# A change to a kernel

A Trainium2 kernel in raw Bass. Each change is traced through the code before it is run; then its result is given, and at the end why.

## The inputs

From the reference program:

~~~python
D_MODEL = 1024
BATCH = 1
SEQ = 1024
DEPTH = 1
CONV_DIM = D_MODEL
CONV_KERNEL = 31
POOL_DIM = D_MODEL
POOL_WINDOWS = (2, 4, 8, 16)
N_POOL_GROUPS = len(POOL_WINDOWS)
POOL_GROUP_DIM = POOL_DIM // N_POOL_GROUPS
POOL_OUT_GROUP_DIM = D_MODEL // N_POOL_GROUPS
D_FF = 2816
FFN_KERNEL = 3
IN_COLS = 2 * CONV_DIM + POOL_DIM + 2 * D_MODEL
EPS = 1e-6
kernel_name = "hybrid_gated_conformer_pool_block"
_drawn_inputs = setup_inputs
def setup_inputs(seed: int = 0) -> dict:
    key = jax.random.key(seed)
    ks = jax.random.split(key, 20)
    f32 = jnp.float32
    nrm = lambda k, shape: jax.random.normal(k, shape, f32)
    L, D = DEPTH, D_MODEL
    return {
        "x": nrm(ks[0], (BATCH, SEQ, D)),
        "w_in": nrm(ks[1], (L, D, IN_COLS)) * D ** -0.5,
        "b_in": nrm(ks[2], (L, IN_COLS)) * 0.02,
        "conv_dw_w": nrm(ks[3], (L, CONV_KERNEL, CONV_DIM)) * CONV_KERNEL ** -0.5,
        "conv_dw_b": nrm(ks[4], (L, CONV_DIM)) * 0.02,
        "conv_ln_g": 1.0 + 0.05 * nrm(ks[5], (L, CONV_DIM)),
        "conv_ln_b": 0.02 * nrm(ks[6], (L, CONV_DIM)),
        "conv_w_out": nrm(ks[7], (L, CONV_DIM, D)) * CONV_DIM ** -0.5,
        "pool_w": nrm(ks[8], (L, N_POOL_GROUPS, POOL_GROUP_DIM, POOL_OUT_GROUP_DIM)) * POOL_GROUP_DIM ** -0.5,
        "pool_scale": 1.0 + 0.05 * nrm(ks[9], (L, D)),
        "mix_w_out": nrm(ks[10], (L, D, D)) * D ** -0.5,
        "norm_mix": 1.0 + 0.05 * nrm(ks[11], (L, D)),
        "ffn_w_up": nrm(ks[12], (L, D, 2 * D_FF)) * D ** -0.5,
        "ffn_dw_w": nrm(ks[13], (L, FFN_KERNEL, 2 * D_FF)) * FFN_KERNEL ** -0.5,
        "ffn_dw_b": nrm(ks[14], (L, 2 * D_FF)) * 0.02,
        "ffn_w_down": nrm(ks[15], (L, D_FF, D)) * D_FF ** -0.5,
        "norm_ffn": 1.0 + 0.05 * nrm(ks[16], (L, D)),
        "norm_final": 1.0 + 0.05 * nrm(ks[17], (D,)),
    }
def setup_inputs(seed=0):
    import zlib
    import numpy as np
    out = dict(_drawn_inputs(seed))
    spreads = {}
    factors = {'b_in': 6.445,
     'conv_dw_b': 4.413,
     'conv_ln_g': 2.858,
     'conv_ln_b': 8.0,
     'ffn_dw_b': 4.066,
     'pool_scale': 3.492,
     'norm_ffn': 2.711}
    for name, (base, spread) in spreads.items():
        noise = np.random.default_rng([zlib.crc32(name.encode()), seed]).standard_normal(out[name].shape)
        drawn = base * np.exp(spread * noise) if base else spread * noise
        out[name] = __import__('jax').numpy.asarray(drawn.astype(out[name].dtype))
    for name, factor in factors.items():
        out[name] = (out[name] * factor).astype(out[name].dtype)
    return out
~~~

## The kernel

This version passes the check below. Parts that the changes do not touch are left out, as marked.

~~~python
EPS = 1e-6
P = 128
SEQ = 1024
HALF = SEQ // 2
DM = 1024
KT = DM // P
TAPS = 31
PAD = TAPS - 1
WINDOWS = (2, 4, 8, 16)
NG = len(WINDOWS)
WPAD = max(WINDOWS)
D_FF = 2816
FT = D_FF // P
CH = 8 * P
CHUNK_PAIRS = 2
# ... lines 16 to 23 stand in the diff
NPAR = _n
START = tuple((x[0], int(x[1])) for x in (
# ... lines 26 to 30 left out
CHUNK, TURN = {}, {}
# ... lines 32 to 35 left out
        TURN[_kind, _i] = sum(2 if k == "m" else 1 for k, _ in TURN)
N_PAIRS, T_PAIRS = CHUNK["a", PAIR0] - 2 * PAIR0, TURN["a", PAIR0] - 2 * PAIR0
N_OUT = 5 * KT
N_MIX = N_OUT + KT
N_FFN = N_MIX + KT
UPC = 2 * CHUNK_PAIRS
DNC = 2
# ... lines 43 to 49 stand in the diff
    import concourse.bass as bass
    from concourse import mybir
    from contextlib import ExitStack
    f32, f32r = mybir.dt.float32, mybir.dt.float32r
# ... lines 54 to 59 stand in the diff
            return ctx.enter_context(nc.sbuf_tensor(name, [P, cols], dt))
        def two_views(name_f32, name_f32r, cols):
# ... lines 62 to 64 left out
        def sem(name):
            return ctx.enter_context(nc.semaphore(name))
        def sems(*names):
            return [sem(n) for n in names]
        TS = KT * SEQ
        h_hi, h_lo = sb("h_hi", TS, f32r), sb("h_lo", TS, f32r)
        res = sb("res", TS)
        cv, cv_r = two_views("cv", "cv_r", TS)
        ga, ga_r = two_views("ga", "ga_r", TS)
        raw = sb("raw", 2 * CH)
        w_hi, w_lo = sb("w_hi", 2 * CH, f32r), sb("w_lo", 2 * CH, f32r)
# ... lines 76 to 84 stand in the diff
        def bank(n, a=0, b=HALF):
            return ps[:, n * HALF + a:n * HALF + b]
        def tile(t, i, a=0, b=SEQ):
            return t[:, bass.ds(i * SEQ + a, b - a)]
        def span(h):
            return h * HALF, (h + 1) * HALF
        def par1(name, i):
            return par[:, bass.ds(i + _cols[name], 1)]
        csum = tmp[:, 2 * GLW:2 * GLW + SEQ]
        sgb = tmp[:, 2 * GLW + SEQ:2 * GLW + 2 * SEQ]
# ... lines 95 to 110 stand in the diff
        pw_raw = res[:, 4 * SEQ:6 * SEQ]
        pp_hi = [ga_r[:, i * SEQ:(i + 1) * SEQ] for i in range(2)]
        pp_lo = [ga_r[:, (2 + i) * SEQ:(3 + i) * SEQ] for i in range(2)]
# ... lines 114 to 141 stand in the diff
                eng.wait_ge(s, v)
        def out_of(turn):
            return 2 * turn + 2
        @block.sync
        def _(sp):
            x_s, x_d = res[:, :].rearrange("p (k n) -> p k n", k=KT), xT.rearrange("(k p) n -> p k n", p=P)
            for h in range(2):
                for q in range(2):
# ... lines 150 to 158 stand in the diff
                    sp.dma_start(raw[:, s * CH:(s + 1) * CH],
                                 wstream[bass.ds((2 * i + s) * P, P), :]).then_inc(raw_loaded[s], 16)
            o_d = outT.rearrange("(k p) n -> p k n", p=P)
# ... lines 162 to 178 stand in the diff
                pool.sem_inc(split_go, 1)
                r, hi, lo = (t[:, s * CH:(s + 1) * CH] for t in (raw, w_hi, w_lo))
                pool.tensor_scalar(hi, r, 1.0, 0.0, ALU.mult, ALU.add).then_inc(w_hi_done, 1)
                pool.wait_ge(w_hi_done, n + 1)
                pool.tensor_tensor(lo, r, hi.bitcast(f32), ALU.subtract).then_inc(w_split, 1)
            def beside(what, i):
# ... lines 185 to 202 left out
                if what == "w":
# ... lines 204 to 206 left out
                    pool.tensor_scalar(pw_hi[i % 2], r, 1.0, 0.0, ALU.mult, ALU.add).then_inc(pw_hi_done, 1)
                    pool.wait_ge(pw_hi_done, i + 1)
                    pool.tensor_tensor(pw_lo[i % 2], r, pw_hi[i % 2].bitcast(f32), ALU.subtract).then_inc(pw_lo_done, 1)
# ... lines 210 to 263 stand in the diff
                    act.wait_ge(*((s1_half, turn + 1) if h == 0 else (second, second_val)))
                    hold(turn)
# ... lines 266 to 275 left out
                read_out(turn, w_used, n + 1, tile(cv, c), ACT.Sigmoid, bias=par1("b_in", KT + c))
            def gate_a(c, turn, n):
                read_out(turn, w_used, n + 1, tile(ga, c), ACT.Sigmoid, bias=par1("b_in", 3 * KT + c))
            def gate_b(c, turn, n):
                wait(act, gb_done, c)
                if isinstance(c, int) and c == 0:
                    act.wait_ge(p_mean, 2 * NG)
                read_out(turn, w_used, n + 1, sgb, ACT.Sigmoid, bias=par1("b_in", 4 * KT + c))
# ... lines 284 to 293 left out
                    read_out(turn + m, pool_mm, 2 * g + m + 1, tile(res, 2 * g + m), ACT.Copy, scale=par1("scale", 2 * g + m))
# ... lines 295 to 305 left out
            def gate_pair(c):
                gate_a(c, 2 * c + T_PAIRS, 2 * c + N_PAIRS)
                gate_b(c, 2 * c + T_PAIRS + 1, 2 * c + N_PAIRS + 1)
            with act.Fori(PAIR0, MEAN_AT) as c:
                gate_pair(c)
            def ln_squares(c0, c1):
                for c in range(c0, c1):
                    act.wait_ge(ln["d"], c + 1)
                    wait(act, ln["sum"], c - 1)
                    act.activation(sq[c % 2], tile(cv, c), ACT.Square).then_inc(ln["sq"], 1)
            ln_squares(0, 4)
# ... lines 317 to 333 stand in the diff
            with act.Fori(0, KT // 2) as i:
                for j in range(2):
                    act.wait_ge(co_m, 2 * i + j + 1)
                    act.activation(tile(cv_r, 2 * i + j), tile(res, 2 * i + j), ACT.Copy).then_inc(co_hi, 1)
# ... lines 338 to 351 stand in the diff
                    act.activation(tile(h_hi, k, *span(h)), nt[k % 4], ACT.Copy).then_inc(n2[h]["hi"], 1)
            def up(p, s, gs, n, dn_need):
# ... lines 354 to 360 left out
                act.activation(acc_b[s], slot(2 * s + 1), ACT.Identity, bias=par1("ffn_b", p + FT), scale=par1("ffn_w", (p + FT) * 3 + 2)).then_inc(f_accb, 1)
                act.wait_ge(f_g, p + 1)
# ... lines 363 to 369 stand in the diff
                n = N_FFN + UPC + 12 * i
# ... lines 371 to 375 left out
            with act.Fori(1, STEPS // 2) as i:
# ... lines 377 to 432 stand in the diff
            for t in px + pst:
                dve.memset(t[:, 0:WPAD], 0.0).then_inc(pads, 1)
            dve.wait_ge(pads, 7)
            def conv(c, between=(), at=None):
                base = c * (TAPS - 1)
# ... lines 438 to 445 left out
                        dve.tensor_scalar(acc, glu(c, t), w, par1("conv_b", c), ALU.mult, ALU.add).then_inc(conv_tap, 1)
# ... lines 447 to 460 left out
            def pool_mean(g):
                w = WINDOWS[g]
                for j in range(2):
                    dve.wait_ge(s1_out, out_of(TURN["p", 2 * g + j]))
                    src, d, n = px[j], 1, 0
                    while d < w:
                        added(dve.tensor_tensor(pst[n][:, WPAD:], src[:, WPAD:], src[:, WPAD - d:WPAD - d + SEQ], ALU.add))
                        src, d, n = pst[n], 2 * d, 1 - n
# ... lines 469 to 475 left out
            for c in range(2, 5):
                pool_mean(c - 1)
# ... lines 478 to 487 stand in the diff
                if k == 0:
                    dve.tensor_copy(csum, sq[0]).then_inc(summed, 1)
                else:
                    dve.tensor_tensor(csum, csum, sq[k % 2], ALU.add).then_inc(summed, 1)
            for c in range(KT):
                centre(c)
# ... lines 494 to 504 stand in the diff
                    dve.tensor_tensor(tile(h_lo, c, *span(h)), tile(cv, c, *span(h)), tile(h_hi, c, *span(h)).bitcast(f32),
                                      ALU.subtract).then_inc(z_lo, 1)
            dve.wait_ge(s1_out, out_of(TURN["a", KT - 1]))
            dve.wait_ge(gb_done, KT)
            with dve.Fori(0, KT // 2) as i:
                for j in range(2):
# ... lines 511 to 513 left out
                    dve.wait_ge(co_a, m + 1)
                    dve.tensor_tensor(tile(res, m), tile(ga, m), tile(res, m), ALU.add).then_inc(co_m, 1)
# ... lines 516 to 535 stand in the diff
                    dve.wait_ge(started, p + 1)
                    for d, s_done in ((1, first_tap), (2, done)):
# ... lines 538 to 546 left out
            def down(q, n):
                for m in range(KT):
                    if m % 4 == 3:
                        dve.wait_ge(w_used, n + m // 4 + 1)
                    else:
# ... lines 552 to 558 stand in the diff
                n = N_FFN + UPC + 12 * i
# ... lines 560 to 569 left out
            def last_add(h, m):
                dve.wait_ge(x2_mm, h * KT + m + 1)
                t = tile(res, m, *span(h))
# ... lines 573 to 597 stand in the diff
            def three(out, a_hi, a_lo, b_hi, b_lo, start, stop):
# ... lines 599 to 601 left out
            def half_tile(s, out, h, mov_hi, mov_lo, ready=None):
                for k in range(KT):
                    if ready:
                        pe.wait_ge(*ready(h, k))
                    c = s * CH + k * P
# ... lines 607 to 643 stand in the diff
                    wait(pe, s1_out, 2 * turn + h - 1)
                    last = half_tile(s, slot(1, *span(h)), h, h_hi, h_lo)
# ... lines 646 to 668 left out
            def gate_pairs(c0, c1):
                with pe.Fori(c0, c1) as c:
# ... lines 671 to 708 stand in the diff
                    if dn is not None:
                        pe.wait_ge(dn_ev, dn + 2 * s + j)
                    project(n + j, j, 2 * s + j, h_hi, h_lo)
            def down(q, n, gs):
                pe.wait_ge(f_lo, 2 * q + 2)
                for m in range(KT):
# ... lines 715 to 720 left out
                    for h in range(2):
                        last = down_half(slot(m % 4, *span(h)), m, h, gs)
                    last.then_inc(w_used if m % 4 == 3 else dn_mm, 1)
            def down_half(out, m, h, gs):
                for k in range(2):
                    c = (m // 4) * CH + ((m % 4) * 2 + k) * P
                    last = three(out, w_hi[:, c:c + P], w_lo[:, c:c + P],
# ... lines 728 to 734 stand in the diff
                for s in range(2):
                    up(4 * i + 2 + s, s, n + 2 * s, None if isinstance(i, int) else 16 * i - 3)
# ... lines 737 to 742 left out
                ffn(i)
# ... lines 744 to 759 stand in the diff
                    if m % 4 == 0:
                        pe.wait_ge(w_split, n + m // 4 + 1)
# ... lines 762 to 772 stand in the diff
        k, n = w.shape
# ... lines 774 to 786 left out
    def per_channel(v):
        return v.reshape(-1, P).T
    edge = np.zeros((NG, WPAD), np.float32)
# ... lines 790 to 799 stand in the diff
    pw = np.ascontiguousarray(pool_w[0].reshape(NG, 2, P, 2, P).transpose(2, 0, 1, 3, 4).reshape(P, 2 * CH))
# ... lines 801 to 814 left out
~~~

## The check

Each version is built for the chip and then run in the instruction-level simulator with its race detector on. The run must end, and the outputs must be finite and agree with the reference within bounds. A version can fail by a data race, a semaphore race, a deadlock, NaN or inf, wrong values, a read of memory that it has not written, or a refusal by the build. The simulator fills memory that was never written with NaN and refuses most reads of bytes that still belong to an earlier tile.

## Change 1, to the kernel above

~~~diff
--- before.py
+++ after.py
@@ -16,8 +16,8 @@
 STEPS = FT // CHUNK_PAIRS
 _cols = {}
 _n = 0
-for _name, _w in (("b_in", 5 * KT), ("conv_w", KT * TAPS), ("conv_b", KT), ("ln_g", KT), ("ln_b", KT),
-                  ("scale", KT), ("norm_mix", KT), ("norm_ffn", KT), ("norm_final", KT),
+for _name, _w in (("norm_mix", KT), ("b_in", 5 * KT), ("conv_w", KT * TAPS), ("conv_b", KT), ("ln_g", KT),
+                  ("ln_b", KT), ("scale", KT), ("norm_ffn", KT), ("norm_final", KT),
                   ("ffn_w", 2 * FT * 3), ("ffn_b", 2 * FT), ("edge", NG * WPAD)):
     _cols[_name] = _n
     _n += _w
@@ -43,7 +43,7 @@
 NCHUNKS = N_FFN + STEPS * (UPC + DNC)
 BESIDE = {2: ["glu0"], 4: ["w0", "w1"], 5: ["glu1"], 8: ["lo0", "cs0"], 9: ["glu2"], 12: ["lo1", "cs1", "w2"],
           13: ["glu3"], 16: ["lo2", "cs2", "w3"], 17: ["glu4"], 20: ["cs3"], 21: ["lo3"], 22: ["glu5", "gb0"],
-          23: ["gb1"], 25: ["glu6", "cs4"], 28: ["cs5"], 29: ["glu7"], 32: ["cs6"], 35: ["cs7"]}
+          23: ["gb1"], 25: ["glu6", "cs4"], 28: ["cs5"], 29: ["glu7"], 32: ["cs6"]}
 for _c in range(PAIR0, KT):
     BESIDE.setdefault(N_PAIRS + 2 * _c + 3, []).append(f"gb{_c}")
 def build(nc, xT, wstream, pool_w, params, outT):
@@ -54,6 +54,7 @@
     ACT = mybir.ActivationFunctionType
     ALU = mybir.AluOpType
     MEAN_AT = 5
+    LAST_SQUARES = 2
     ctx = ExitStack()
     with ctx:
         def sb(name, cols, dt=f32):
@@ -76,9 +77,8 @@
         GLW = PAD + SEQ + 2
         tmp = sb("tmp", 2 * GLW + 2 * SEQ + WPAD)
         par = sb("par", NPAR)
-        ones = sb("ones", P)
-        ident = sb("ident", P)
-        small = sb("small", 64)
+        eps = sb("eps", 1)
+        mean_w = sb("mean_w", P)
         ps = ctx.enter_context(nc.psum_tensor("ps", [P, 4 * SEQ], f32))
         def slot(n, a=0, b=SEQ):
             return ps[:, n * SEQ + a:n * SEQ + b]
@@ -95,16 +95,16 @@
         def glu(c, a, n=SEQ):
             return tmp[:, bass.ds((c % 2) * GLW + a, n)]
         sq = [tmp[:, i * GLW:i * GLW + SEQ] for i in range(2)]
-        diag = tmp[:, 0:SEQ]
         acc_a = [tmp[:, i * SEQ:(i + 1) * SEQ] for i in range(2)]
         acc_b = [tmp[:, (2 + i) * SEQ:(3 + i) * SEQ] for i in range(2)]
+        n2_rinv = [tmp[:, h * GLW + HALF:h * GLW + SEQ] for h in range(2)]
         nt = [tmp[:, 2 * GLW + i * HALF:2 * GLW + (i + 1) * HALF] for i in range(4)]
-        n1_sq = [tmp[:, i * HALF:(i + 1) * HALF] for i in range(KT)]
+        n1_sq = [[t[:, i * HALF:(i + 1) * HALF] for i in range(KT)] for t in (tmp, cv)]
         n1_nt = [cv[:, (8 + i) * HALF:(9 + i) * HALF] for i in range(4)]
-        n1_diag = cv[:, 12 * HALF:13 * HALF]
+        n1_rinv = [cv[:, (12 + h) * HALF:(13 + h) * HALF] for h in range(2)]
         nf_sq = [tmp[:, i * HALF:(i + 1) * HALF] for i in range(2)]
         nf_sum = tmp[:, 2 * HALF:3 * HALF]
-        nf_diag = tmp[:, 3 * HALF:4 * HALF]
+        nf_rinv = [tmp[:, (3 + h) * HALF:(4 + h) * HALF] for h in range(2)]
         XW = WPAD + SEQ
         px = [cv[:, 6 * SEQ:6 * SEQ + XW], ga[:, 6 * SEQ:6 * SEQ + XW]]
         pst = [tmp[:, 2 * GLW + SEQ:2 * GLW + SEQ + XW], res[:, 6 * SEQ:6 * SEQ + XW]]
@@ -114,28 +114,28 @@
         GW = 4 * P
         pw_hi = [ga_r[:, (4 + i) * SEQ:(4 + i) * SEQ + GW] for i in range(2)]
         pw_lo = [ga_r[:, (4 + i) * SEQ + GW:(4 + i) * SEQ + 2 * GW] for i in range(2)]
-        par_loaded, pw_loaded, out_stored = sems("par_loaded", "pw_loaded", "out_stored")
+        gain_loaded, par_loaded, pw_loaded, out_stored = sems("gain_loaded", "par_loaded", "pw_loaded", "out_stored")
         xre_loaded = sem("xre_loaded")
         x_loaded = [[sem(f"x_loaded{h}{q}") for q in range(2)] for h in range(2)]
         raw_loaded = [sem(f"raw_loaded{s}") for s in range(2)]
         split_go, w_hi_done, w_split, w_used = sems("split_go", "w_hi_done", "w_split", "w_used")
         consts, act_go = sems("consts", "act_go")
         s1_half, s1_out, pool_mm = sems("s1_half", "s1_out", "pool_mm")
-        n1 = [{n: sem(f"n1_{h}_{n}") for n in ("sq_a", "sq_v", "sum", "ss", "std", "rinv", "diag", "bc", "val", "hi", "lo")} for h in range(2)]
+        n1 = [{n: sem(f"n1_{h}_{n}") for n in ("sq_a", "sq_v", "sum", "var", "std", "rinv", "val", "hi", "lo_v", "lo_p")} for h in range(2)]
         pads, sums, pw_hi_done, pw_lo_done, p_mean, p_hi, p_lo = sems(
             "pads", "sums", "pw_hi_done", "pw_lo_done", "p_mean", "p_hi", "p_lo")
         val_out, glu_done, conv_tap, conv_last, cv_done, cs_done, gb_done = sems(
             "val_out", "glu_done", "conv_tap", "conv_last", "cv_done", "cs_done", "gb_done")
-        ln = {n: sem("ln_" + n) for n in ("mean", "d", "sq", "sum", "ss", "std", "rinv", "diag", "bc", "n", "z")}
+        ln = {n: sem("ln_" + n) for n in ("mean", "d", "sq", "sum", "var", "std", "rinv", "n", "z")}
         z_hi, z_lo = sems("z_hi", "z_lo")
         co_a, co_m, co_hi, co_lo = sems("co_a", "co_m", "co_hi", "co_lo")
-        x1_done = sem("x1_done")
+        x1_done, mix_half = sems("x1_done", "mix_half")
         n2_sq, n2_sum = sems("n2_sq", "n2_sum")
-        n2 = [{n: sem(f"n2_{h}_{n}") for n in ("ss", "std", "rinv", "diag", "bc", "val", "hi", "lo")} for h in range(2)]
+        n2 = [{n: sem(f"n2_{h}_{n}") for n in ("var", "std", "rinv", "val", "hi", "lo_v", "lo_p")} for h in range(2)]
         f_acca, f_accb, f_ca1, f_ca, f_cb1, f_cb, f_gelu, f_g, f_hi, f_lo, dn_mm, dn_ev = sems(
             "f_acca", "f_accb", "f_ca1", "f_ca", "f_cb1", "f_cb", "f_gelu", "f_g", "f_hi", "f_lo", "dn_mm", "dn_ev")
-        x2_mm, x2_done = sems("x2_mm", "x2_done")
-        nf = [{n: sem(f"nf_{h}_{n}") for n in ("zero", "sq", "sum", "ss", "std", "rinv", "diag", "bc", "out")} for h in range(2)]
+        x2_mm, x2_done, last_gain, last_out = sems("x2_mm", "x2_done", "last_gain", "last_out")
+        nf = [{n: sem(f"nf_{h}_{n}") for n in ("sq", "sum", "var", "std", "rinv", "out")} for h in range(2)]
         block = ctx.enter_context(nc.Block())
         def wait(eng, s, v):
             if not (isinstance(v, int) and v <= 0):
@@ -150,9 +150,10 @@
                     k, (a, b) = slice(4 * q, 4 * q + 4), span(h)
                     sp.dma_start(x_s[:, k, a:b], x_d[:, k, a:b]).then_inc(x_loaded[h][q], 16)
                 if h == 0:
-                    sp.dma_start(par[:, :], params).then_inc(par_loaded, 16)
+                    sp.dma_start(par[:, 0:KT], params[:, 0:KT]).then_inc(gain_loaded, 16)
                     for s in range(2):
                         sp.dma_start(raw[:, s * CH:(s + 1) * CH], wstream[s * P:(s + 1) * P, :]).then_inc(raw_loaded[s], 16)
+            sp.dma_start(par[:, KT:], params[:, KT:]).then_inc(par_loaded, 16)
             with sp.Fori(1, NCHUNKS // 2) as i:
                 for s in range(2):
                     sp.wait_ge(w_split, 2 * i + s - 1)
@@ -162,17 +163,16 @@
             for h in range(2):
                 for q in range(4):
                     k, (a, b) = slice(2 * q, 2 * q + 2), span(h)
-                    sp.wait_ge(nf[h]["out"], 2 * (q + 1))
+                    if h and q == 3:
+                        sp.wait_ge(last_out, 2)
+                    else:
+                        sp.wait_ge(nf[h]["out"], 2 * (q + 1))
                     sp.dma_start(o_d[:, k, a:b], x_s[:, k, a:b]).then_inc(out_stored, 16)
             sp.wait_ge(out_stored, 128)
         @block.gpsimd
         def _(pool):
-            pool.memset(ones[:, :], 1.0).then_inc(consts, 1)
-            pool.memset(small[:, 60:61], EPS).then_inc(consts, 1)
-            pool.memset(ident[:, :], 0.0).then_inc(consts, 1)
-            pool.wait_ge(consts, 3)
-            pool.affine_select(out=ident[:, :], in_=ident[:, :], compare_op=ALU.not_equal, fill=1.0,
-                               base=0, pattern=[[-1, P]], channel_multiplier=1).then_inc(consts, 1)
+            pool.memset(mean_w[:, :], 1.0 / DM).then_inc(consts, 1)
+            pool.memset(eps[:, :], EPS).then_inc(consts, 1)
             def split(n, s, i):
                 pool.wait_ge(raw_loaded[s], 16 * (i + 1))
                 wait(pool, w_used, n - 1)
@@ -210,54 +210,74 @@
             LOOSE = max(BESIDE) // 2 + 1
             for n in range(2):
                 split(n, n, 0)
-            for k in range(1, KT):
-                pool.wait_ge(n1[1]["sq_a"], k + 1)
+            def low_halves(z, h, bufs):
+                for k in range(1, KT, 2):
+                    pool.wait_ge(z["hi"], k + 1)
+                    pool.tensor_tensor(tile(h_lo, k, *span(h)), bufs[k % 4], tile(h_hi, k, *span(h)).bitcast(f32),
+                                       ALU.subtract).then_inc(z["lo_p"], 1)
+            pool.wait_ge(n1[1]["sq_a"], 1)
+            for k in range(1, KT - LAST_SQUARES):
                 if k > 1:
                     pool.wait_ge(n1[1]["sum"], k - 1)
-                pool.tensor_tensor(n1_sq[0], n1_sq[0], n1_sq[k], ALU.add).then_inc(n1[1]["sum"], 1)
+                pool.wait_ge(n1[1]["sq_a"], k + 1)
+                pool.tensor_tensor(n1_sq[1][0], n1_sq[1][0], n1_sq[1][k], ALU.add).then_inc(n1[1]["sum"], 1)
+            low_halves(n1[1], 1, n1_nt)
             for n in range(2, 2 * LOOSE):
                 split(n, n % 2, n // 2)
                 for x in BESIDE.get(n, ()):
                     beside(x[:-1], int(x[-1]))
-            with pool.Fori(LOOSE, NCHUNKS // 2) as i:
-                for s in range(2):
-                    split(2 * i + s, s, i)
-            for h in range(2):
-                for m in range(KT):
+            def splits(i0, i1):
+                with pool.Fori(i0, i1) as i:
+                    for s in range(2):
+                        split(2 * i + s, s, i)
+            splits(LOOSE, N_FFN // 2 + 1)
+            for h in range(2):
+                low_halves(n2[h], h, nt)
+            splits(N_FFN // 2 + 1, NCHUNKS // 2)
+            for h in range(2):
+                n = KT - LAST_SQUARES * h
+                for m in range(1, n):
                     pool.wait_ge(nf[h]["sq"], m + 1)
-                    if m:
-                        pool.wait_ge(nf[h]["sum"], m)
-                    else:
-                        pool.wait_ge(nf[h]["zero"], 1)
-                    pool.tensor_tensor(nf_sum, nf_sum, nf_sq[m % 2], ALU.add).then_inc(nf[h]["sum"], 1)
+                    if m > 1:
+                        pool.wait_ge(nf[h]["sum"], m - 1)
+                    elif h:
+                        pool.wait_ge(nf[0]["var"], 1)
+                    pool.tensor_tensor(nf_sum, nf_sq[0] if m == 1 else nf_sum, nf_sq[m % 2], ALU.add).then_inc(nf[h]["sum"], 1)
+            pool.wait_ge(nf[1]["sq"], KT)
+            last = [tile(res, k, *span(1)) for k in range(KT - 2, KT)]
+            for j in range(2):
+                pool.tensor_scalar(last[j], last[j], par1("norm_final", KT - 2 + j), None, ALU.mult).then_inc(last_gain, 1)
+            pool.wait_ge(nf[1]["rinv"], 1)
+            for j in range(2):
+                pool.wait_ge(last_gain, j + 1)
+                pool.tensor_tensor(last[j], last[j], nf_rinv[1], ALU.mult).then_inc(last_out, 1)
         @block.scalar
         def _(act):
-            eps = small[:, 60:61]
+            def deviation(z, dst, var, halves=1):
+                act.wait_ge(z["var"], halves)
+                act.activation(dst, var, ACT.Sqrt, bias=eps[:, :]).then_inc(z["std"], 1)
             def square1(h, k):
                 act.wait_ge(x_loaded[h][k // 4], 16)
-                if h:
-                    act.wait_ge(n1[0]["ss"], 1)
-                act.activation(n1_sq[k], tile(res, k, *span(h)), ACT.Square).then_inc(n1[h]["sq_a"], 1)
-            def deviation1(h):
-                act.wait_ge(n1[h]["ss"], 1)
-                act.activation(small[:, 8 * h:8 * h + 4], bank(4 + 2 * h, 0, 4), ACT.Sqrt, bias=eps, scale=1.0 / DM).then_inc(n1[h]["std"], 1)
+                act.activation(n1_sq[h][k], tile(res, k, *span(h)), ACT.Square).then_inc(n1[h]["sq_a"], 1)
             def high1(h, k):
                 act.wait_ge(n1[h]["val"], k + 1)
                 act.activation(tile(h_hi, k, *span(h)), n1_nt[k % 4], ACT.Copy).then_inc(n1[h]["hi"], 1)
-            act.wait_ge(consts, 4)
             for k in range(0, KT, 2):
                 square1(0, k)
-            deviation1(0)
+            act.wait_ge(consts, 2)
+            deviation(n1[0], n1_rinv[0], bank(4))
             for k in range(KT):
                 high1(0, k)
                 square1(1, k)
-            deviation1(1)
+            deviation(n1[1], n1_rinv[1], bank(6))
             for k in range(KT):
                 high1(1, k)
             def hold(i):
                 if not isinstance(i, int):
                     act.sem_inc(act_go, 1)
-            act.wait_ge(n1[1]["lo"], KT)
+            act.wait_ge(n1[1]["lo_v"], KT // 2)
+            act.wait_ge(n1[1]["lo_p"], KT // 2)
+            act.wait_ge(par_loaded, 16)
             act.dma_start(pw_raw, pool_w).then_inc(pw_loaded, 16)
             def read_out(turn, second, second_val, out_ap, func, **kw):
                 for h in range(2):
@@ -317,17 +337,26 @@
             gate_a(MEAN_AT, 2 * MEAN_AT + T_PAIRS, 2 * MEAN_AT + N_PAIRS)
             ln_squares(4, KT)
             gate_b(MEAN_AT, 2 * MEAN_AT + T_PAIRS + 1, 2 * MEAN_AT + N_PAIRS + 1)
-            act.wait_ge(ln["ss"], 1)
-            act.activation(small[:, 16:16 + KT], slot(3, 0, KT), ACT.Sqrt, bias=eps, scale=1.0 / DM).then_inc(ln["std"], 1)
-            gate_pair(MEAN_AT + 1)
+            deviation(ln, csum, slot(3), 2)
+            def ln_silu(c0, c1):
+                for c in range(c0, c1):
+                    act.wait_ge(ln["n"], c + 1)
+                    act.activation(tile(cv, c), tile(cv, c), ACT.Silu, bias=par1("ln_b", c), scale=par1("ln_g", c)).then_inc(ln["z"], 1)
+            gate_a(MEAN_AT + 1, 2 * (MEAN_AT + 1) + T_PAIRS, 2 * (MEAN_AT + 1) + N_PAIRS)
+            ln_silu(0, 3)
+            gate_b(MEAN_AT + 1, 2 * (MEAN_AT + 1) + T_PAIRS + 1, 2 * (MEAN_AT + 1) + N_PAIRS + 1)
+            ln_silu(3, 6)
             gate_a(KT - 1, 2 * (KT - 1) + T_PAIRS, 2 * (KT - 1) + N_PAIRS)
-            for c in range(KT):
-                act.wait_ge(ln["n"], c + 1)
-                act.activation(tile(cv, c), tile(cv, c), ACT.Silu, bias=par1("ln_b", c), scale=par1("ln_g", c)).then_inc(ln["z"], 1)
-            gate_b(KT - 1, 2 * (KT - 1) + T_PAIRS + 1, 2 * (KT - 1) + N_PAIRS + 1)
-            for h in range(2):
+            ln_silu(6, KT)
+            act.wait_ge(gb_done, KT - 1)
+            turn = TURN["b", KT - 1]
+            for h in range(2):
+                act.wait_ge(*((s1_half, turn + 1) if h == 0 else (w_used, N_OUT)))
+                act.activation(sgb[:, h * HALF:(h + 1) * HALF], slot(1, *span(h)), ACT.Sigmoid,
+                               bias=par1("b_in", 5 * KT - 1)).then_inc(s1_out, 1)
                 for c in range(KT):
-                    act.wait_ge(ln["z"], c + 1)
+                    if h == 0:
+                        act.wait_ge(ln["z"], c + 1)
                     act.activation(tile(h_hi, c, *span(h)), tile(cv, c, *span(h)), ACT.Copy).then_inc(z_hi, 1)
             act.wait_ge(z_lo, 2 * KT)
             xr = xT.rearrange("(k p) n -> p k n", p=P)
@@ -338,14 +367,17 @@
                 act.wait_ge(co_lo, 2 * i + 2)
                 act.dma_start(res[:, bass.ds(2 * i * SEQ, 2 * SEQ)].rearrange("p (k n) -> p k n", k=2),
                               xr[:, bass.ds(2 * i, 2), :]).then_inc(xre_loaded, 16)
-            for k in range(KT):
+            for k in range(KT - 1):
                 act.wait_ge(x1_done, k + 1)
                 wait(act, n2_sum, k - 1)
                 act.activation(sq[k % 2], tile(res, k), ACT.Square).then_inc(n2_sq, 1)
-            for h in range(2):
-                z = n2[h]
-                act.wait_ge(z["ss"], 1)
-                act.activation(small[:, 32 + 8 * h:36 + 8 * h], slot(3, h * HALF, h * HALF + 4), ACT.Sqrt, bias=eps, scale=1.0 / DM).then_inc(z["std"], 1)
+            act.wait_ge(n2_sum, KT - 2)
+            for h in range(2):
+                act.wait_ge(x1_done, KT + h)
+                act.activation(sq[(KT - 1) % 2][:, h * HALF:(h + 1) * HALF], tile(res, KT - 1, *span(h)),
+                               ACT.Square).then_inc(n2_sq, 1)
+            for h in range(2):
+                deviation(n2[h], n2_rinv[h], slot(2, *span(h)))
             for h in range(2):
                 for k in range(KT):
                     act.wait_ge(n2[h]["val"], k + 1)
@@ -363,7 +395,8 @@
                 if dn_need is not None:
                     act.wait_ge(w_used, dn_need)
                 act.activation(tile(cv_r, gs), acc_b[s], ACT.Copy).then_inc(f_hi, 1)
-            act.wait_ge(n2[1]["lo"], KT)
+            act.wait_ge(n2[1]["lo_v"], KT // 2)
+            act.wait_ge(n2[1]["lo_p"], KT // 2)
             up(0, 0, 0, N_FFN, None)
             up(1, 1, 1, N_FFN + 2, None)
             def ffn(i):
@@ -377,56 +410,54 @@
                 ffn(i)
             for h in range(2):
                 z = nf[h]
-                act.wait_ge(z["zero"], 1)
                 for m in range(KT):
                     act.wait_ge(x2_done, h * KT + m + 1)
                     if m >= 2:
                         act.wait_ge(z["sum"], m - 1)
+                    elif h:
+                        act.wait_ge(nf[0]["sum"], KT - 1)
                     act.activation(nf_sq[m % 2], tile(res, m, *span(h)), ACT.Square).then_inc(z["sq"], 1)
-                act.wait_ge(z["ss"], 1)
-                act.activation(small[:, 16 + 8 * h:20 + 8 * h], bank(6, 0, 4), ACT.Sqrt, bias=eps, scale=1.0 / DM).then_inc(z["std"], 1)
+                    if h and m == 2:
+                        deviation(nf[0], nf_rinv[0], bank(6))
+            deviation(nf[1], nf_rinv[1], bank(7))
         @block.vector
         def _(dve):
-            def invert(z, std, n, dst, fresh=None):
+            def invert(z, dst):
                 dve.wait_ge(z["std"], 1)
-                dve.reciprocal(small[:, std + n:std + 2 * n], small[:, std:std + n]).then_inc(z["rinv"], 1)
+                dve.reciprocal(dst, dst).then_inc(z["rinv"], 1)
+            def normed(z, h, gain, rinv, bufs):
                 dve.wait_ge(z["rinv"], 1)
-                if fresh:
-                    dve.wait_ge(*fresh)
-                for j in range(n):
-                    dve.tensor_scalar(dst[:, j * P:(j + 1) * P], ident[:, :], small[:, std + n + j:std + n + j + 1], None,
-                                      ALU.mult).then_inc(z["diag"], 1)
-            def normed(z, h, gain, src_bc, bufs, base):
+                shared = z is not n1[0]
+                lows = [0]
                 def low(k):
-                    dve.wait_ge(z["hi"], base + k + 1)
-                    dve.tensor_tensor(tile(h_lo, k, *span(h)), bufs[k % len(bufs)], tile(h_hi, k, *span(h)).bitcast(f32),
-                                      ALU.subtract).then_inc(z["lo"], 1)
+                    if shared and k % 2:
+                        return
+                    dve.wait_ge(z["hi"], k + 1)
+                    dve.tensor_tensor(tile(h_lo, k, *span(h)), bufs[k % 4], tile(h_hi, k, *span(h)).bitcast(f32),
+                                      ALU.subtract).then_inc(z["lo_v"], 1)
+                    lows[0] += 1
                 for k in range(KT):
-                    wait(dve, z["lo"], base + k - len(bufs) + 1)
-                    dve.scalar_tensor_tensor(out=bufs[k % len(bufs)], in0=tile(res, k, *span(h)), scalar=par1(gain, k),
-                                             in1=src_bc, op0=ALU.mult, op1=ALU.mult).then_inc(z["val"], 1)
+                    if k >= 4:
+                        if shared and k % 2:
+                            dve.wait_ge(z["lo_p"], k // 2 - 1)
+                        else:
+                            dve.wait_ge(z["lo_v"], k // 2 - 1 if shared else k - 3)
+                    dve.scalar_tensor_tensor(out=bufs[k % 4], in0=tile(res, k, *span(h)), scalar=par1(gain, k),
+                                             in1=rinv, op0=ALU.mult, op1=ALU.mult).then_inc(z["val"], 1)
                     if k:
                         low(k - 1)
                 low(KT - 1)
-            dve.wait_ge(consts, 4)
+                dve.wait_ge(z["lo_v"], lows[0])
+                if shared:
+                    dve.wait_ge(z["lo_p"], KT // 2)
             for k in range(1, KT, 2):
                 dve.wait_ge(x_loaded[0][k // 4], 16)
-                dve.tensor_tensor(n1_sq[k], tile(res, k, *span(0)), tile(res, k, *span(0)), ALU.mult).then_inc(n1[0]["sq_v"], 1)
-            for n in (4, 2, 1):
-                if n == 4:
-                    dve.wait_ge(n1[0]["sq_a"], KT // 2)
-                    dve.wait_ge(n1[0]["sq_v"], KT // 2)
-                else:
-                    dve.wait_ge(n1[0]["sum"], 3 - n)
-                dve.tensor_tensor(tmp[:, 0:n * HALF], tmp[:, 0:n * HALF], tmp[:, n * HALF:2 * n * HALF], ALU.add).then_inc(n1[0]["sum"], 1)
+                dve.tensor_tensor(n1_sq[0][k], tile(res, k, *span(0)), tile(res, k, *span(0)), ALU.mult).then_inc(n1[0]["sq_v"], 1)
+            dve.wait_ge(gain_loaded, 16)
+            for h in range(2):
+                invert(n1[h], n1_rinv[h])
+                normed(n1[h], h, "norm_mix", n1_rinv[h], n1_nt)
             dve.wait_ge(par_loaded, 16)
-            for h in range(2):
-                invert(n1[h], 8 * h, 4, n1_diag, (n1[0]["bc"], 1) if h else None)
-                dve.wait_ge(n1[h]["bc"], 1)
-                if h:
-                    dve.wait_ge(n1[0]["lo"], KT)
-                normed(n1[h], h, "norm_mix", bank(5 + 2 * h), n1_nt, 0)
-            dve.wait_ge(n1[1]["lo"], KT)
             for c in range(2):
                 dve.memset(glu(c, 0, PAD), 0.0).then_inc(pads, 1)
             dve.memset(csum, 0.0).then_inc(pads, 1)
@@ -478,10 +509,12 @@
                 conv(c)
             with dve.Fori(5, KT) as c:
                 conv(c)
-            dve.wait_ge(ln["mean"], 1)
+            dve.wait_ge(cs_done, KT - 1)
+            dve.wait_ge(cv_done, KT)
+            dve.tensor_tensor(csum, csum, tile(cv, KT - 1), ALU.add).then_inc(cs_done, 1)
+            dve.wait_ge(ln["mean"], 2)
             def centre(c):
-                dve.scalar_tensor_tensor(out=tile(cv, c), in0=slot(2), scalar=-1.0 / DM, in1=tile(cv, c),
-                                         op0=ALU.mult, op1=ALU.add).then_inc(ln["d"], 1)
+                dve.tensor_tensor(tile(cv, c), tile(cv, c), slot(2), ALU.subtract).then_inc(ln["d"], 1)
             def add_square(squared, summed, k):
                 dve.wait_ge(squared, k + 1)
                 wait(dve, summed, k)
@@ -494,11 +527,10 @@
                 if c:
                     add_square(ln["sq"], ln["sum"], c - 1)
             add_square(ln["sq"], ln["sum"], KT - 1)
-            dve.wait_ge(ln["sum"], KT)
-            invert(ln, 16, KT, diag)
-            dve.wait_ge(ln["bc"], 1)
+            invert(ln, csum)
+            dve.wait_ge(ln["rinv"], 1)
             for c in range(KT):
-                dve.tensor_tensor(tile(cv, c), slot(2), tile(cv, c), ALU.mult).then_inc(ln["n"], 1)
+                dve.tensor_tensor(tile(cv, c), tile(cv, c), csum, ALU.mult).then_inc(ln["n"], 1)
             for h in range(2):
                 for c in range(KT):
                     dve.wait_ge(z_hi, h * KT + c + 1)
@@ -516,20 +548,20 @@
                     dve.wait_ge(co_hi, m + 1)
                     dve.tensor_tensor(tile(ga_r, m), tile(res, m), tile(cv_r, m).bitcast(f32), ALU.subtract).then_inc(co_lo, 1)
             dve.wait_ge(xre_loaded, 16 * (KT // 2))
-            for m in range(KT):
+            for m in range(KT - 1):
                 dve.wait_ge(w_used, N_MIX + m + 1)
                 dve.tensor_tensor(tile(res, m), slot(m % 2), tile(res, m), ALU.add).then_inc(x1_done, 1)
                 if m:
                     add_square(n2_sq, n2_sum, m - 1)
-            add_square(n2_sq, n2_sum, KT - 1)
-            dve.wait_ge(n2_sum, KT)
-            for h in range(2):
-                invert(n2[h], 32 + 8 * h, 4, diag[:, h * HALF:(h + 1) * HALF])
-            for h in range(2):
-                dve.wait_ge(n2[h]["bc"], 1)
-                if h:
-                    dve.wait_ge(n2[0]["lo"], KT)
-                normed(n2[h], h, "norm_ffn", slot(2, *span(h)), nt, 0)
+            for h in range(2):
+                dve.wait_ge(*((mix_half, 1) if h == 0 else (w_used, N_FFN)))
+                dve.tensor_tensor(tile(res, KT - 1, *span(h)), slot((KT - 1) % 2, *span(h)), tile(res, KT - 1, *span(h)),
+                                  ALU.add).then_inc(x1_done, 1)
+                if h == 0:
+                    add_square(n2_sq, n2_sum, KT - 2)
+            for h in range(2):
+                invert(n2[h], n2_rinv[h])
+                normed(n2[h], h, "norm_ffn", n2_rinv[h], nt)
             def up(p, s, gs):
                 for f, acc, started, first_tap, done, n in ((p, acc_a[s], f_acca, f_ca1, f_ca, 2 * s),
                                                             (p + FT, acc_b[s], f_accb, f_cb1, f_cb, 2 * s + 1)):
@@ -552,7 +584,6 @@
                         dve.wait_ge(dn_mm, 6 * q + m - m // 4 + 1)
                     wait(dve, dn_ev, 8 * q + m)
                     dve.tensor_tensor(tile(res, m), slot(m % 4), tile(res, m), ALU.add).then_inc(dn_ev, 1)
-            dve.wait_ge(n2[1]["lo"], KT)
             for s in range(2):
                 up(s, s, s)
             def ffn(i):
@@ -573,25 +604,22 @@
                 dve.tensor_tensor(t, bank((h * KT + m) % 6), t, ALU.add).then_inc(x2_done, 1)
             def final(h, k):
                 if k == 0:
-                    dve.wait_ge(nf[h]["bc"], 1)
+                    dve.wait_ge(nf[h]["rinv"], 1)
                 t = tile(res, k, *span(h))
-                dve.scalar_tensor_tensor(out=t, in0=t, scalar=par1("norm_final", k), in1=bank(7),
+                dve.scalar_tensor_tensor(out=t, in0=t, scalar=par1("norm_final", k), in1=nf_rinv[h],
                                          op0=ALU.mult, op1=ALU.mult).then_inc(nf[h]["out"], 1)
-            dve.memset(nf_sum, 0.0).then_inc(nf[0]["zero"], 1)
             for m in range(KT):
                 last_add(0, m)
             for m in range(3):
                 last_add(1, m)
-            invert(nf[0], 16, 4, nf_diag)
-            dve.wait_ge(nf[0]["ss"], 1)
-            dve.memset(nf_sum, 0.0).then_inc(nf[1]["zero"], 1)
+            invert(nf[0], nf_rinv[0])
             for m in range(3, KT):
                 last_add(1, m)
                 final(0, m - 3)
             for k in range(KT - 3, KT):
                 final(0, k)
-            invert(nf[1], 24, 4, nf_diag, (nf[0]["bc"], 1))
-            for k in range(KT):
+            invert(nf[1], nf_rinv[1])
+            for k in range(KT - 2):
                 final(1, k)
         @block.tensor
         def _(pe):
@@ -607,37 +635,43 @@
                     last = three(out, w_hi[:, c:c + P], w_lo[:, c:c + P],
                                  tile(mov_hi, k, *span(h)), tile(mov_lo, k, *span(h)), k == 0, k == KT - 1)
                 return last
-            def project(n, s, dst, mov_hi, mov_lo, ready=None):
+            def project(n, s, dst, mov_hi, mov_lo, ready=None, half_sem=None):
                 pe.wait_ge(w_split, n + 1)
                 for h in range(2):
                     last = half_tile(s, slot(dst, *span(h)), h, mov_hi, mov_lo, ready)
-                last.then_inc(w_used, 1)
-            def pair_half(n, dst, h, ready, half_sem=None):
-                if h == 0:
-                    pe.wait_ge(w_split, n + 2)
+                    if h or half_sem:
+                        last.then_inc(w_used if h else half_sem, 1)
+            def pair_half(n, dst, h, ready, half_sem=None, between=(), at=None):
                 for k in range(KT):
-                    pe.wait_ge(ready, k + 1)
+                    if k == at:
+                        between()
+                    pe.wait_ge(*ready(k))
                     for j in range(2):
+                        if h == 0 and k == 0:
+                            pe.wait_ge(w_split, n + j + 1)
                         c = ((n + j) % 2) * CH + k * P
                         last = three(slot(dst + j, *span(h)), w_hi[:, c:c + P], w_lo[:, c:c + P],
                                      tile(h_hi, k, *span(h)), tile(h_lo, k, *span(h)), k == 0, k == KT - 1)
                         if k == KT - 1 and (h or (j and half_sem)):
                             last.then_inc(w_used if h else half_sem, 1)
-            def sum_positions(dst, src, n, done):
-                for j in range(n):
-                    last = nc.tensor.matmul(dst[:, j:j + 1], src[:, j * P:(j + 1) * P], ones[:, 0:1],
-                                            start=True, stop=True)
+            def mean_of(dst, srcs, done):
+                for i, (waits, src) in enumerate(srcs):
+                    for w in waits:
+                        pe.wait_ge(*w)
+                    last = nc.tensor.matmul(dst, mean_w[:, :], src, start=i == 0, stop=i == len(srcs) - 1)
                 last.then_inc(done, 1)
-            pe.wait_ge(consts, 4)
-            def broadcast1(h):
-                z = n1[h]
-                pe.wait_ge(z["sum"], 3 if h == 0 else KT - 1)
-                sum_positions(bank(4 + 2 * h), n1_sq[0], 4, z["ss"])
-                pe.wait_ge(z["diag"], 4)
-                nc.tensor.matmul(bank(5 + 2 * h), ones[:, :], n1_diag, start=True, stop=True).then_inc(z["bc"], 1)
-            for h in range(2):
-                broadcast1(h)
-                pair_half(0, 0, h, n1[h]["lo"], s1_half)
+            def low_of(z, shared):
+                if not shared:
+                    return lambda k: (z["lo_v"], k + 1)
+                return lambda k: (z["lo_p"] if k % 2 else z["lo_v"], k // 2 + 1)
+            pe.wait_ge(consts, 2)
+            mean_of(bank(4), [([(n1[0]["sq_v" if k % 2 else "sq_a"], k // 2 + 1)], n1_sq[0][k]) for k in range(KT)], n1[0]["var"])
+            def variance1():
+                first, rest = KT - LAST_SQUARES - 1, range(KT - LAST_SQUARES, KT)
+                mean_of(bank(6), [([(n1[1]["sq_a"], k + 1)], n1_sq[1][k]) for k in rest]
+                        + [([(n1[1]["sum"], first)], n1_sq[1][0])], n1[1]["var"])
+            pair_half(0, 0, 0, low_of(n1[0], False), s1_half, variance1, KT - 1)
+            pair_half(0, 0, 1, low_of(n1[1], True), s1_half)
             def through_slot1(kind_n, s, turn):
                 pe.wait_ge(w_split, kind_n + 1)
                 for h in range(2):
@@ -671,38 +705,34 @@
                     for j in range(2):
                         through_slot1(2 * c + N_PAIRS + j, j, 2 * c + T_PAIRS + j)
             gate_pairs(PAIR0, MEAN_AT)
-            pe.wait_ge(cs_done, KT)
-            for h in range(2):
-                last = nc.tensor.matmul(slot(2, *span(h)), ones[:, :], csum[:, h * HALF:(h + 1) * HALF], start=True, stop=True)
-            last.then_inc(ln["mean"], 1)
+            for h in range(2):
+                mean_of(slot(2, *span(h)), [([(cs_done, KT)], csum[:, h * HALF:(h + 1) * HALF])], ln["mean"])
             gate_pairs(MEAN_AT, MEAN_AT + 1)
-            pe.wait_ge(ln["sum"], KT)
-            sum_positions(slot(3, 0, KT), csum, KT, ln["ss"])
-            gate_pairs(MEAN_AT + 1, MEAN_AT + 2)
-            pe.wait_ge(ln["diag"], KT)
-            for h in range(2):
-                last = nc.tensor.matmul(slot(2, *span(h)), ones[:, :], diag[:, h * HALF:(h + 1) * HALF], start=True, stop=True)
-            last.then_inc(ln["bc"], 1)
-            gate_pairs(MEAN_AT + 2, KT)
-            def pairs(first_n, read_out, mov_hi, mov_lo, ready):
+            for h in range(2):
+                mean_of(slot(3, *span(h)), [([(ln["sum"], KT)], csum[:, h * HALF:(h + 1) * HALF])], ln["var"])
+            gate_pairs(MEAN_AT + 1, KT)
+            def pairs(first_n, free, read_out, mov_hi, mov_lo, ready, last_half=None):
                 def two(i):
                     for j in range(2):
-                        wait(pe, read_out, 2 * i + j - 1)
-                        project(first_n + 2 * i + j, j, j, mov_hi, mov_lo, ready if isinstance(i, int) and j == 0 else None)
+                        if isinstance(i, int) and i == 0:
+                            pe.wait_ge(*free[j])
+                        else:
+                            pe.wait_ge(read_out, 2 * i + j - 1)
+                        project(first_n + 2 * i + j, j, j, mov_hi, mov_lo,
+                                ready if isinstance(i, int) and i == 0 and j == 0 else None,
+                                last_half if isinstance(i, int) and i and j else None)
                 two(0)
-                with pe.Fori(1, KT // 2) as i:
+                n = KT // 2 - (last_half is not None)
+                with pe.Fori(1, n) as i:
                     two(i)
-            pe.wait_ge(val_out, KT)
-            pe.wait_ge(s1_out, out_of(TURN["b", KT - 1]))
-            pairs(N_OUT, co_a, h_hi, h_lo, lambda h, k: (z_lo, h * KT + k + 1))
-            pe.wait_ge(co_a, KT)
-            pairs(N_MIX, x1_done, cv_r, ga_r, lambda h, k: (co_lo, k + 1))
-            pe.wait_ge(n2_sum, KT)
-            for h in range(2):
-                sum_positions(slot(3, h * HALF, h * HALF + 4), csum[:, h * HALF:(h + 1) * HALF], 4, n2[h]["ss"])
-            for h in range(2):
-                pe.wait_ge(n2[h]["diag"], 4)
-                nc.tensor.matmul(slot(2, *span(h)), ones[:, :], diag[:, h * HALF:(h + 1) * HALF], start=True, stop=True).then_inc(n2[h]["bc"], 1)
+                if last_half is not None:
+                    two(KT // 2 - 1)
+            pairs(N_OUT, ((val_out, KT), (s1_out, out_of(TURN["b", KT - 1]))), co_a, h_hi, h_lo, lambda h, k: (z_lo, h * KT + k + 1))
+            pairs(N_MIX, ((co_a, KT - 1), (co_a, KT)), x1_done, cv_r, ga_r, lambda h, k: (co_lo, k + 1), mix_half)
+            for h in range(2):
+                a, b = span(h)
+                mean_of(slot(2, a, b), [([(n2_sum, KT - 1)], csum[:, a:b]), ([(n2_sq, KT + h)], sq[(KT - 1) % 2][:, a:b])],
+                        n2[h]["var"])
             def up(p, s, n, dn):
                 wait(pe, f_cb, p - 1)
                 for j in range(2):
@@ -728,7 +758,7 @@
                                  tile(cv_r, gs + k, *span(h)), tile(ga_r, gs + k, *span(h)), k == 0, k == 1)
                 return last
             for h in range(2):
-                pair_half(N_FFN, 0, h, n2[h]["lo"])
+                pair_half(N_FFN, 0, h, low_of(n2[h], True))
             up(1, 1, N_FFN + 2, None)
             def ffn(i):
                 n = N_FFN + UPC + 12 * i
@@ -744,16 +774,11 @@
             q, n = STEPS - 1, NCHUNKS - 2
             pe.wait_ge(f_lo, 2 * q + 2)
             pe.wait_ge(dn_ev, 8 * q)
-            def statistics(h):
+            def variance(h):
                 z = nf[h]
-                pe.wait_ge(z["sum"], KT)
-                sum_positions(bank(6), nf_sum, 4, z["ss"])
-            def broadcast(h):
-                z = nf[h]
-                pe.wait_ge(z["diag"], 4)
-                if h:
-                    pe.wait_ge(nf[0]["out"], KT)
-                nc.tensor.matmul(bank(7), ones[:, :], nf_diag, start=True, stop=True).then_inc(z["bc"], 1)
+                n = KT - LAST_SQUARES * h
+                mean_of(bank(6 + h), [([(z["sum"], n - 1)], nf_sum)] + [([(z["sq"], m + 1)], nf_sq[m % 2]) for m in range(n, KT)],
+                        z["var"])
             for h in range(2):
                 for m in range(KT):
                     t = h * KT + m
@@ -762,11 +787,8 @@
                     wait(pe, x2_done, t - 5)
                     down_half(bank(t % 6), m, h, 0).then_inc(x2_mm, 1)
                     if h and m == 2:
-                        statistics(0)
-                    if h and m == 4:
-                        broadcast(0)
-            statistics(1)
-            broadcast(1)
+                        variance(0)
+            variance(1)
 def lay_out(np, x, w_in, b_in, conv_dw_w, conv_dw_b, conv_ln_g, conv_ln_b, conv_w_out, pool_w, pool_scale,
             mix_w_out, norm_mix, ffn_w_up, ffn_dw_w, ffn_dw_b, ffn_w_down, norm_ffn, norm_final):
     def block_tiles(w):
@@ -790,10 +812,10 @@
     for g, w in enumerate(WINDOWS):
         edge[g] = w / np.minimum(np.arange(1, WPAD + 1), w)
     params = np.ascontiguousarray(np.concatenate([
-        per_channel(b_in[0]),
+        per_channel(norm_mix[0]), per_channel(b_in[0]),
         conv_dw_w[0].reshape(TAPS, KT, P).transpose(2, 1, 0).reshape(P, KT * TAPS),
         per_channel(conv_dw_b[0]), per_channel(conv_ln_g[0]), per_channel(conv_ln_b[0]), per_channel(pool_scale[0]),
-        per_channel(norm_mix[0]), per_channel(norm_ffn[0]), per_channel(norm_final),
+        per_channel(norm_ffn[0]), per_channel(norm_final),
         ffn_dw_w[0].reshape(3, 2 * FT, P).transpose(2, 1, 0).reshape(P, 2 * FT * 3),
         per_channel(ffn_dw_b[0]), np.broadcast_to(edge.reshape(1, -1), (P, NG * WPAD)),
     ], axis=1))
~~~

### Trace

1. Hunks in order.
- `_cols` and `lay_out` move `norm_mix` to the front of `par`. `cs7` leaves `BESIDE`. `LAST_SQUARES = 2` is new.
- `ones`, `ident`, `small` become `eps` and `mean_w`.
- The diagonal buffers become `n1_rinv` (cv), `n2_rinv` and `nf_rinv` (tmp). `n1_sq[1]` moves into cv.
- Semaphores `var`, `lo_v`, `lo_p`, `mix_half`, `last_gain`, `last_out` and `gain_loaded` appear.
- SP splits the `par` load. Its last store waits on `last_out`.
- Pool gains odd low halves, shorter sums and the last two output tiles.
- ACT gains `deviation`, interleaved `ln_silu`, an open-coded last gate, a halved last n2 square and a changed tail.
- DVE gains in-place `invert`, a new `normed`, the last `csum` add and halved mix adds.
- PE gains `mean_of` on banks 4 to 7, `pairs` with `free`, and `variance`.

2. Parameters. The concatenation order in `lay_out` is norm_mix, b_in, conv_w, conv_b, ln_g, ln_b, scale, norm_ffn, norm_final, matching `_cols`. DVE waits `gain_loaded` 16 before reading columns 0 to 7, and `par_loaded` 16 before later parameters. ACT waits `par_loaded` before `read_out`. This closes for the printed users.

3. First norm, half 0. ACT makes `sq_a` 1 to 4 for even k and DVE makes `sq_v` 1 to 4 for odd k. PE waits `k // 2 + 1` on the matching one. `var` 1 leads to `std` 1, then the reciprocal, then `rinv` 1. Buffer k=4 is rewritten after `lo_v` 1, which is the read of k=0. Each link has its increment.

4. First norm, half 1. Pool runs k=1..5, so `sum` reaches 5. `variance1` waits `first` = 8-2-1 = 5, then `sq_a` 7 and 8. PE calls it before waiting for `lo_v` 8, and ACT's squares depend only on `val` up to 8, so no cycle arises. In the shared `normed`, k=5 waits `lo_p` 1 (Pool's k=1) and k=7 waits `lo_p` 2 (Pool's k=3). The closing waits are 4 and 4, and both totals are 4. Closed.

5. Does the LayerNorm lose an increment with `cs7` gone? DVE waits `cs_done` 7, adds tile 7 and increments to 8, and PE waits for `KT` = 8. Pool's `cs` body is left out. `mean` gets two increments and the wait is 2. `var` gets two and `deviation(ln, csum, slot(3), 2)` waits 2. `centre` has one PSUM input, which is legal on VectorE.

6. Can the last gate overwrite `h_hi` under PE? ACT writes `span(0)` after `s1_half` reaches `turn + 1`, when PE has finished the only half that reads that span. `span(1)` follows `w_used` 40. PE's next slot 0 use waits `val_out` 8 and `z_lo`; slot 1 waits `s1_out`. Those lines close it.

7. Mix. `two(3)` with j=0 waits `x1_done` 5 and j=1 waits 6, which are the reads of tiles 4 and 5. `mix_half` is incremented once, by chunk 55's first half. DVE then reads bank 2 while PE writes bank 3, which are different banks. `n2_sq` runs to 9 and `n2_sum` to 7. PE waits 7, then 8 + h. The counts agree.

8. Does `n2_rinv` or `nt` overlay something live? `n2_rinv[0]` is the second half of `sq[0]`, read last for `n2_sum` 7, which PE requires before `var`. `n2_rinv[1]` is written after `n2[1]["var"]`. However, `nt[1]` is `tmp[2*GLW+512 : 2*GLW+1024]`, exactly `csum[:, 512:1024]`, which PE reads in `mean_of` for h=1. DVE runs `invert(n2[0])` then `normed(n2[0])`. It writes `nt[0]`, then `nt[1]` at k=1, and only afterwards does `low(0)` wait for `hi` 1. Its waits so far, `std` and `rinv` of n2[0], follow from `n2[0]["var"]` alone. No printed edge orders that write after the h=1 matmul. PE issues that matmul directly behind the h=0 group, while DVE has an ACT square root, a reciprocal and one product in front, so actual overlap is unlikely. Still, this is a possible write-after-read race.

9. Pool's split loops. `splits(LOOSE, 29)` ends at chunk 57, which needs `w_used` 56, and the mix supplies that. The low halves come next, then chunk 58 needs `w_used` 57, after the first FFN pair. PE waits `w_split` 57 and 58 for that pair. No cycle here.

10. Final norm, half 0. Pool has `n = 8` and runs m=1..7, so `nf[0]["sum"]` ends at 7. ACT at m=2 waits 1, at m=4 waits 3, and at m=7 waits 6. All are reachable. `variance(0)` waits 7 and writes bank 6. Pool waits `nf[0]["var"]` before rewriting `nf_sum` for half 1.

11. Final norm, half 1. Pool has `n = KT - LAST_SQUARES * h` = 6 and runs `range(1, 6)`, so `nf[1]["sum"]` gets five increments: m=1 gives 1, m=3 gives 3, m=5 gives 5. PE's `variance(1)` waits `n - 1` = 5, which is consistent. ACT still loops `for m in range(KT)` with `if m >= 2: act.wait_ge(z["sum"], m - 1)`. At m=2 it waits 1, at m=6 it waits 5, and at m=7 it waits 6. Does anything else increment this semaphore? The only printed `.then_inc(nf[h]["sum"], 1)` is Pool's, and its loop has ended. ACT therefore never issues the square for m=7.

12. Consequences. `nf[1]["sq"]` stops at 7. Pool stands at `pool.wait_ge(nf[1]["sq"], KT)`. PE's `variance(1)` waits for `sq` 8. DVE's `invert(nf[1], ...)` waits for `std`. SP waits for `nf[1]["out"]`. No engine can release ACT, whatever the timing.

13. Remaining output code. Pool's last two tiles and DVE's `range(KT - 2)` partition the eight tiles, and `last_out` 2 covers the final store. `nf_rinv` at tmp halves 3 and 4 is apart from `nf_sq` and `nf_sum`. These places hold, but those of half 1 are not reached.

14. Weighing. Two faults stand. The `nt[1]` overwrite is earlier, but it rests on a missing edge whose accesses would normally be well apart in time; a strict ordering detector could report it first. The unreachable wait for `sum` 6 is certain on every schedule and stops the run before the last store. The forecast is a hang in the final norm, with the data race as the alternative.

Verdict before the run: it deadlocks (chance of passing: 2 in 100).

### Result

The version failed with a data race.

~~~text
RaceCondition: Single-core race (core 0)
WRITE(tmp) without proper synchronization with prior op READ(tmp) which is PE instruction #2802, but this WRITE is only synchronized with PE instructions through #2801.
Prior Instruction I-5611 :  PE Matmult wait:S[n2_sum]>=7 out=[dt.float32@ps_set+2560:[[4096, 128], [1, 512]]] in=[dt.float32@tmp_set+2624:[[4176, 128], [1, 512]], dt.float32@mean_w_set:[[128, 128], [1, 128]]] start_tensor_calc=True stop_tensor_calc=False tile_size=(128, 128) tile_position=(0, 0) 
Current Instruction I-2562 : DVE TensorScalarPtr out=[dt.float32@tmp_set+2624:[[4176, 128], [1, 512]]] in=[dt.float32@res_set+1024:[[8192, 128], [1, 512]], dt.float32@par_set+329:[[584, 128], [1, 1]], dt.float32@tmp_set+512:[[4176, 128], [1, 512]]] op0=AluOpType.mult reverse0=False op1=AluOpType.mult reverse1=False apply_transpose=False is_tensor_scalar_addr=False is_scalar_tensor_tensor=True is_tensor_tensor_scan=False negate_second_output=False  update:S[n2_0_val]++1
~~~

## Trying a fix

Step 8 found this: PE #2802 reads `csum[:, 512:1024]`, `tmp` 2624; DVE I-2562 writes the same columns as `nt[1]`, synchronised only through #2801. A repair must make DVE wait for `n2[1]["var"]`. Step 11's unreachable `nf[1]["sum"]` 6 needs a cap at 5.

~~~diff
--- before.py
+++ after.py
@@ -414,5 +414,5 @@
                     act.wait_ge(x2_done, h * KT + m + 1)
                     if m >= 2:
-                        act.wait_ge(z["sum"], m - 1)
+                        act.wait_ge(z["sum"], min(m - 1, KT - LAST_SQUARES * h - 1))
                     elif h:
                         act.wait_ge(nf[0]["sum"], KT - 1)
@@ -562,4 +562,5 @@
             for h in range(2):
                 invert(n2[h], n2_rinv[h])
+                dve.wait_ge(n2[1]["var"], 1)
                 normed(n2[h], h, "norm_ffn", n2_rinv[h], nt)
             def up(p, s, gs):
~~~

`n2[1]["var"]` follows the h=1 matmuls, which need `n2_sq` 9 and no normed value, so DVE's new wait closes no cycle. In the last half the cap gives 5 at m=7; Pool's fifth addition has by then read square 5 in `nf_sq[1]`, so overwriting is safe. `variance(1)` then gets `sq` 8. The remaining risk is the FFN and output tail, which the failed run never showed to hold; their printed counts agree. Chance of passing: 88 in 100.

The patched version passed the check.

The run confirms that both waits together satisfy the check; neither hunk was run alone, and the version was not run on a chip. The patch cures the overwrite. "A repair must make DVE wait" is too strong: an ACT wait for both halves before `std`, or a `nt[1]` placed clear of `csum`, would do. The new wait also holds the k=0 product, which `nt[1]` does not need, so that product's overlap is given up; placed before k=1 it would suffice.

## Why change 1 failed

A write needs an edge from the last read of its bytes; the Trainium skill's big-picture page calls unsynchronised concurrent access a real hazard. Before the change, `n2[0]["bc"]` came behind both `sum_positions` groups in PE's order. After it, DVE goes on from `n2[0]["var"]`, which PE raises before the h=1 group reads `csum[:, 512:1024]`. A wait also needs enough increments: Pool formerly made all eight.

On a chip, a square root, a reciprocal and a product precede the write, so an actual overlap looks unlikely. Not run.

The trace in hindsight. Step 8 found the exact pair and the missing edge. Step 14 then went wrong in its ranking. It placed this, as "a missing edge whose accesses would normally be well apart in time", below the certain hang, although it granted that a strict ordering detector could report it first. The stated check runs a race detector, which judges synchronisation and not likely timing. The printed order settles the ranking: `normed(n2[0], ...)` runs before all of DVE's FFN work, whereas the starved wait sits in the final norm. A missing edge met earlier comes first. Step 4 also gives two waits in the wrong order: `variance1` lists `rest` first, so PE waits for `sq_a` 7 and 8 and only then for `sum` 5. That slip does not change its conclusion.

The hang in steps 11 and 12 is supported by the printed counts: five increments against a wait for 6. The failed run stopped before it could show that. The patched version does not have it, because the `min` gives 5 at m=7, and the fifth addition is also the last one that reads the buffer being overwritten.

To carry over. When one combined handshake is split into per-half signals and scratch buffers alias the summed data, check that each first write waits for the last read of its own bytes, also when that read belongs to the other half. Rank such a missing edge by where it stands in the program, not by how far apart the accesses would probably run. When a loop of increments is shortened, recount the largest value that every waiter asks for.
